# A change to a kernel

A Trainium2 kernel in raw Bass. Each change is traced through the code before it is run; then its result is given, and at the end why.

## The inputs

From the reference program:

~~~python
D_MODEL = 1024
BATCH = 1
SEQ = 1024
DEPTH = 1
HEAD_DIM = 64
MIX_WIDTH = D_MODEL
NSA_HEADS = (MIX_WIDTH // 2) // HEAD_DIM
NSA_KV_GROUPS = 2
NSA_GROUP_SIZE = NSA_HEADS // NSA_KV_GROUPS
NSA_WIDTH = NSA_HEADS * HEAD_DIM
NSA_KV_WIDTH = NSA_KV_GROUPS * HEAD_DIM
CMP_BLOCK = 32
CMP_STRIDE = 16
CMP_HIDDEN = 256
SEL_BLOCK = 64
SEL_TOPK = 16
SEL_FORCE = 1e4
WINDOW = 512
Q_BLOCK = 128
RWKV_HEADS = (MIX_WIDTH - NSA_WIDTH) // HEAD_DIM
RWKV_WIDTH = RWKV_HEADS * HEAD_DIM
DECAY_LORA = 64
AAA_LORA = 64
GATE_LORA = 128
RWKV_GN_EPS = 64e-5
D_FF = 2816
MEM_TOKENS = 256
MEM_HEADS = 4
MEM_HEAD_DIM = D_MODEL // MEM_HEADS
ROPE_THETA = 10000.0
NORM_EPS = 1e-6
NEG_INF = -1e30
NSA_SPLITS = (NSA_WIDTH,) + (NSA_KV_WIDTH,) * 6 + (3 * NSA_HEADS,)
RWKV_SPLITS = (RWKV_WIDTH,) * 3 + (DECAY_LORA, AAA_LORA, GATE_LORA)
NSA_COLS = sum(NSA_SPLITS)
RWKV_COLS = sum(RWKV_SPLITS)
IN_COLS = NSA_COLS + RWKV_COLS
kernel_name = 'hybrid_nsa_rwkv7_macaron_block'
~~~

The reference program's inputs, by name, type and shape:

~~~text
x: float32 [1, 1024, 1024]
mem: float32 [1, 256, 1024]
ffn1_pre_g: float32 [1, 1024]
ffn1_w_gate: float32 [1, 1024, 2816]
ffn1_w_up: float32 [1, 1024, 2816]
ffn1_w_down: float32 [1, 2816, 1024]
ffn1_post_g: float32 [1, 1024]
mix_pre_g: float32 [1, 1024]
w_in: float32 [1, 1024, 3096]
cmp_pe_k: float32 [1, 32, 64]
cmp_w1_k: float32 [1, 2048, 256]
cmp_w2_k: float32 [1, 256, 64]
cmp_pe_v: float32 [1, 32, 64]
cmp_w1_v: float32 [1, 2048, 256]
cmp_w2_v: float32 [1, 256, 64]
nsa_out_g: float32 [1, 512]
rwkv_mu: float32 [1, 1792]
rwkv_w0: float32 [1, 512]
rwkv_w2: float32 [1, 64, 512]
rwkv_a0: float32 [1, 512]
rwkv_a2: float32 [1, 64, 512]
rwkv_g2: float32 [1, 128, 512]
rwkv_k_k: float32 [1, 512]
rwkv_k_a: float32 [1, 512]
rwkv_r_k: float32 [1, 512]
rwkv_gn_g: float32 [1, 512]
rwkv_gn_b: float32 [1, 512]
w_out: float32 [1, 1024, 1024]
mix_post_g: float32 [1, 1024]
mem_pre_g: float32 [1, 1024]
mem_kv_g: float32 [1, 1024]
mem_wq: float32 [1, 1024, 1024]
mem_wk: float32 [1, 1024, 1024]
mem_wv: float32 [1, 1024, 1024]
mem_wo: float32 [1, 1024, 1024]
mem_post_g: float32 [1, 1024]
ffn2_pre_g: float32 [1, 1024]
ffn2_w_gate: float32 [1, 1024, 2816]
ffn2_w_up: float32 [1, 1024, 2816]
ffn2_w_down: float32 [1, 2816, 1024]
ffn2_post_g: float32 [1, 1024]
~~~

## The kernel

This version passes the check below. Parts that the changes do not touch are left out, as marked.

~~~python
from contextlib import ExitStack, contextmanager, nullcontext
import numpy as np
import concourse.bass as bass
from concourse import mybir
P = 128
F32 = mybir.dt.float32
F32R = mybir.dt.float32r
ALU = mybir.AluOpType
ACT = mybir.ActivationFunctionType
AX_X = mybir.AxisListType.X
D = 1024
T = 1024
KD = D // P
TT = T // P
HALF = 512
NORM_EPS = 1e-6
GROUP_EPS = 64e-5
class Core:
# ... lines 19 to 21 left out
    def sem(self, name):
        self.taken.append(self.nc.alloc_semaphore(name=name))
        return self.taken[-1]
    def sems(self, name, n):
        return [self.sem(f"{name}{i}") for i in range(n)]
    def lasting(self, name, n=1):
        return [self.nc.alloc_semaphore(name=f"{name}{i}") for i in range(n)]
# ... lines 29 to 38 left out
    def clear(self):
# ... lines 40 to 43 left out
        with nc.Block() as block:
            @block.sync
            def _(sp):
                for first, last in zip(firsts, lasts):
                    sp.sem_clear(range(first, last + 1))
# ... lines 49 to 51 left out
PLACE = {}
def sbuf(nc, ctx, name, shape, dt=F32):
    PLACE[name] = (nc.sbuf_base + 31) // 32 * 32
# ... lines 55 to 60 stand in the diff
STORED = {"S1": (0, 0), "S3": (1, 0), "A22": (1, 1), "S4": (2, 0), "A12": (2, 1), "S2": (3, 0), "A11": (3, 1)}
UNITS_OF = ((0,), (1,), (2, 3), (4, 5), (6, 7), (8, 9), (10,))
SIX = 6
# ... lines 64 to 67 left out
def down_plan(after):
# ... lines 69 to 101 left out
    for g in range(6 * SIX):
        q, c = g // SIX, g % SIX
        two = chunk_before(q, c, 2)
# ... lines 105 to 167 left out
def ffn_products(core, tag, w_gate, w_up, w_down, kept_dram, hi, lo, y, consts, x_in, x_out, post_gain, spare, lo_name, work_name, half_done=None, first_gain=None,
                 next_gain=None, work=None, raw=None, raw_in=None, junk=None, lead=None, ahead_in=None):
    nc = core.nc
    ident, eps = consts["ident"], consts["eps"]
    F = w_gate.shape[1]
    PAIRS = F // (2 * P)
    LAST = PAIRS - 1
    before, after = first_gain is not None, next_gain is not None
# ... lines 176 to 180 left out
    with core.stage() as ctx:
        begun = raw is not None
        if not begun:
            raw, raw_in = sbuf(nc, ctx, f"{tag}_raw", [P, 2, KD, 2 * P]), core.sem(f"{tag}_raw_in")
# ... lines 185 to 223 left out
        table_in = core.sem(f"{tag}_table_in")
# ... lines 225 to 250 left out
        first_in = core.sems(f"{tag}_first_in", 4)
# ... lines 252 to 302 left out
        def mm_through(q, chunk, half=1):
# ... lines 304 to 339 left out
        def s_parts(n):
            if n:
                return [(s_high[n], s_low[n], s_raw[n])]
            two = [t[0][:, 0:2 * HALF].rearrange("p (a n) -> p a n", n=HALF) for t in (s_low, s_raw)]
# ... lines 344 to 359 left out
        def _(sp):
            def load_first(t):
                if t >= 4:
                    sp.wait_ge(normed[0], t - 3)
                sp.dma_start(x_first[:, t % 4, :], x_in[of_tile(t), :]).then_inc(first_in[t % 4], 16)
# ... lines 365 to 423 left out
            def load_b(k, chunk):
# ... lines 425 to 433 left out
                dst = (early_half, late_half, last_raw, late_half)[k](chunk)
# ... lines 435 to 491 left out
        def _(act):
# ... lines 493 to 661 left out
        def _(dve):
            def first_lo(j):
                high, low = first_weights(j)
# ... lines 665 to 848 left out
            def weights_sum(q, chunk):
                n = tiles_of(chunk)
                early, late = early_half(chunk), late_half(chunk)
# ... lines 852 to 896 left out
            for e in plan:
# ... lines 898 to 909 left out
                elif e[0] == "last_lo":
# ... lines 911 to 913 left out
                    high, low = (last_weights(w, ch)[:, 0:n, :] for w in range(2))
# ... lines 915 to 944 left out
        def _(pe):
# ... lines 946 to 990 left out
            def down(q, u):
                chunk, tiles = chunk_of(u), UNITS_OF[u]
# ... lines 993 to 1065 left out
def make_consts(core, ctx, ident_dram):
    nc = core.nc
    ident = sbuf(nc, ctx, "ident", [P, P])
    eps = sbuf(nc, ctx, "eps", [P, 3])
    loaded, set_ = core.sem("ident_loaded"), core.sem("eps_set")
    with nc.Block() as block:
        @block.sync
        def _(sp):
            sp.dma_start(ident[:], ident_dram).then_inc(loaded, 16)
        @block.vector
        def _(dve):
# ... lines 1077 to 1080 left out
def shape_tables():
    half, NB = 32, 63
# ... lines 1083 to 1093 left out
    return {
        "ident_": np.eye(P, dtype=np.float32),
        "cos_t": np.tile(c, (4, 1)),
        "sin_t": np.concatenate([-s, s, -s, s]),
        "ccos": np.tile(cc, (2, 2)),
        "csin": np.tile(np.concatenate([-cs, cs]), (1, 2)),
# ... lines 1100 to 1106 left out
CH = 64
NCH = T // CH
PAIRS = 4
RW = PAIRS * P
DH = 64
NB = 63
CMP_COL = 5 * P
LEVELS = 5
UNITS = TT * PAIRS
def key_blocks(u):
    i = u // PAIRS
    first = max(0, i - 4)
# ... lines 1119 to 1143 left out
    for e, before in needs.items():
# ... lines 1145 to 1163 left out
        at, eng = min((max(free[g], min(r.values())), g) for g, r in ready.items() if r)
# ... lines 1165 to 1233 left out
def chunk_ops(ops):
    parts = [ops[:, j, :].rearrange("p (x c) -> p x c", c=CH) for j in range(2)]
    return ([x[:, 0:2 * PAIRS].rearrange("p (q w) c -> p q w c", w=2) for x in parts], [x[:, 2 * PAIRS:3 * PAIRS] for x in parts],
            [x[:, 3 * PAIRS:4 * PAIRS] for x in parts])
def rows_of(h):
    return slice(h * CH, (h + 1) * CH)
def crossed(c):
    return c % 2 == 1
OP_LOADS = (12, 10)
def load_pairs(sp, dst, src, exchange, sem):
    for r in range(2) if exchange else ():
        sp.dma_start(dst[rows_of(r)], src[rows_of(1 - r)]).then_inc(sem, 16)
    if not exchange:
        sp.dma_start(dst, src).then_inc(sem, 16)
def load_op(sp, c, which, ops, ops_dram, ops_in):
    (AR, B, K), j = chunk_ops(ops), c % 2
    dst = (AR[j][:, :, 0, :], B[j], K[j], AR[j][:, :, 1, :])[which]
    src = ops_dram[which].rearrange("(q p) t -> p q t", p=P)[:, :, c * CH:(c + 1) * CH]
# ... lines 1252 to 1256 left out
def load_across(sp, c, ARx, ops_dram, ops_in):
    for w, which in enumerate((0, 3)):
        src = ops_dram[which].rearrange("(q p) t -> p q t", p=P)[:, 2:4, c * CH:(c + 1) * CH]
        load_pairs(sp, ARx[c % 2][:, :, w, :], src, not crossed(c), ops_in[c % 2])
def across_of(hi):
    part = hi[:, 7, :].bitcast(F32).rearrange("p (j x) -> p j x", j=2)
    return [part[:, j, 0:4 * CH].rearrange("p (q w c) -> p q w c", q=2, w=2) for j in range(2)]
def load_queries(sp, g, hi, rot_hi, rot_lo, q_in):
    for w, rot in enumerate((rot_hi, rot_lo)):
        src = rot[g % 2 * 4 * DH:(g % 2 + 1) * 4 * DH, g // 2 * P:(g // 2 + 1) * P].rearrange("(h d) t -> d h t", d=DH)
        for half in range(2):
            sp.dma_start(queries_of(hi)[half * CH:(half + 1) * CH, g % 3, w].bitcast(F32), src).then_inc(q_in[g % 3], 16)
def load_keys(sp, w, rot, hi, keys_in):
    for n, row in enumerate((4 * P, 5 * P)):
        src = rot[row:row + 2 * DH, :].rearrange("(g d) t -> d g t", d=DH)
# ... lines 1272 to 1278 stand in the diff
    FAR = 3e38
    plan = joint_plan()
    with core.stage() as ctx:
# ... lines 1282 to 1290 stand in the diff
        bias = sbuf(nc, ctx, f"{tag}_bias", [P, 8, 2])
        den = sbuf(nc, ctx, f"{tag}_den", [P, 8, 2])
        rden = sbuf(nc, ctx, f"{tag}_rden", [P, 8, 2])
# ... lines 1294 to 1332 stand in the diff
        inverted = core.sem(f"{tag}_inverted")
        weighted = core.sem(f"{tag}_weighted")
        scaled = core.sem(f"{tag}_scaled")
        flipped = core.sem(f"{tag}_flipped")
        copied = core.sems(f"{tag}_copied", 2)
# ... lines 1338 to 1343 left out
        products = core.sems(f"{tag}_products", 2)
        by_dve = core.sems(f"{tag}_by_dve", 2)
        by_act = core.sems(f"{tag}_by_act", 2)
        by_pool = core.sems(f"{tag}_by_pool", 2)
# ... lines 1348 to 1362 left out
        def result(j, at, width=CH):
# ... lines 1364 to 1368 left out
        def all_pairs(mask):
            n = mask.shape[-1]
            return mask.unsqueeze(1).unsqueeze(1).broadcast_to([P, 2, 2, n])
        def features(j):
            return ps[j][:, 0, 0:PAIRS * CH]
        def across(c, p):
            return AR[c % 2][:, p] if p < 2 else ARx[c % 2][:, p - 2]
        def chunk(c):
            return slice(c * CH, (c + 1) * CH)
        def rows(h):
            return slice(h * CH, (h + 1) * CH)
        def of_tile(i):
# ... lines 1381 to 1404 stand in the diff
                    load_queries(sp, e[1] // 8 + 3, hi, rot_hi, rot_lo, q_in)
                if e[0] == "rw" and e[1] + 2 < NCH and e[2] in ("ax", "s", "out"):
                    c, j, name = e[1], e[1] % 2, e[2]
                    if name == "ax":
                        sp.wait_ge(products[j], through(pn, c, name))
                        load_across(sp, c + 2, ARx, ops_dram, ops_in)
                        for which in range(3):
                            load_op(sp, c + 2, which, ops, ops_dram, ops_in)
                    elif name == "s":
                        sp.wait_ge(products[j], through(pn, c, name))
# ... lines 1415 to 1421 stand in the diff
            nc.gpsimd.memset(M[0][:], 0.0).then_inc(zeroed, 1)
            nc.gpsimd.memset(win[:, :, :, CMP_COL:CMP_COL + P], 0.0).then_inc(padded, 1)
            nc.gpsimd.memset(kc[:, :, NB:NB + 1].bitcast(F32), 0.0).then_inc(padded, 1)
            nc.gpsimd.memset(vc[:], 0.0).then_inc(padded, 1)
            pool.wait_ge(levels_in, 32)
            pool.wait_ge(eye_in, 16)
            def op(j, out, in0, in1, how):
                nc.gpsimd.tensor_tensor(out, in0, in1, how).then_inc(by_pool[j], 1)
            for e in plan:
# ... lines 1431 to 1436 left out
                if e[0] == "masked":
# ... lines 1438 to 1445 left out
                    if c == 0:
                        pool.wait_ge(decay_in, 32)
                        nc.gpsimd.tensor_copy(end_decay[:, 2:4, 0:NCH:2], decay_x[:, :, 0:NCH:2]).then_inc(decay_set, 1)
        @block.tensor
        def _(pe):
            def score(s):
# ... lines 1452 to 1467 left out
                else:
                    first = max(0, i - 4)
                    parts = [(kw, first, i + 1 - first, 0), (kc, 0, 0, CMP_COL)]
                for key, first, n, col in parts:
                    for m in range(0, max(n, 1), 4):
                        width = min(4, n - m) * P if n else NB + 1
# ... lines 1474 to 1626 left out
        def _(act):
            def exps(s):
# ... lines 1629 to 1632 left out
                if k >= 2:
                    at = slot[:, CMP_COL:CMP_COL + NB]
                    nc.scalar.activation(at, at, ACT.Exp, bias=bias[:, s % 8, 0:1], scale=-1.0,
                                         accum_out=den[:, s % 8, 0:1]).then_inc(exped, 1)
            def finish(u):
                i, pair = u // PAIRS, u % PAIRS
                act.wait_ge(summed, FIRST_FILL[u + 1])
                nc.scalar.copy(oT[:, pair, of_tile(i)], o_ps[:, u % 2, :]).then_inc(o_read, 1)
# ... lines 1641 to 1643 left out
            def tile_mean(i):
                act.wait_ge(tile_summed, i + 1)
                if i == 0:
                    act.wait_ge(kv_stored, 16 * (KD + 1))
                nc.scalar.activation(o_ms[:, of_tile(i)], o_ps[:, 2 + i % 2, :], ACT.Identity,
                                     bias=eps[:, 0:1]).then_inc(tile_ms, 1)
            def recur(c, name):
                j = c % 2
                act.wait_ge(products[j], through(pn, c, name))
                def copy(dst, src):
                    nc.scalar.copy(dst, src).then_inc(by_act[j], 1)
# ... lines 1655 to 1663 left out
                    copy(by_bank(yb[j][:]), result(j, 0))
                elif name == "mean":
                    copy(yT[:, :, chunk(c)], features(j).rearrange("p (q c) -> p q c", c=CH))
# ... lines 1667 to 1678 stand in the diff
                elif e[0] == "copy" and e[1] % 2:
                    copy_probs(act, nc.scalar.copy, e[1])
                elif e[0] == "finish":
# ... lines 1682 to 1690 left out
                elif e[0] == "root_o":
                    act.wait_ge(tile_inverted, 2)
                    nc.scalar.activation(o_ms[:, 0:QW], o_ms[:, 0:QW], ACT.Sqrt).then_inc(mix_rooted, 1)
# ... lines 1694 to 1698 left out
        def _(dve):
            def bias_of(s):
# ... lines 1701 to 1704 left out
                mask = window[:] if k >= 2 and i >= 4 else causal[:, T - cols:T]
# ... lines 1706 to 1730 left out
            def recur(c, name):
# ... lines 1732 to 1736 left out
                if name == "gram_b":
                    if c == 0:
                        dve.wait_ge(gram_in, 16)
                        dve.wait_ge(low_in, 16)
# ... lines 1741 to 1748 left out
                elif name == "gr":
                    if c == 0:
                        dve.wait_ge(eye_in, 16)
                    op(by_bank(GR[j][:, :, 0, :]), result(j, 0), by_bank(AR[j][:, :, 1, :]), ALU.add)
                    op(by_bank(GR[j][:, :, 1, :]), result(j, 1), all_pairs(eye[:]), ALU.add)
                else:
                    if c:
                        dve.wait_ge(products[1 - j], through(pn, c - 1, "out"))
                    else:
                        dve.wait_ge(decay_set, 1)
                    nc.vector.tensor_tensor(by_bank(M[1 - j][:]), result(j, 0), by_bank(end_decay[:, :, c:c + 1].broadcast_to([P, PAIRS, CH])),
                                            ALU.mult).then_inc(state, 1)
            for e in plan:
                if e[0] == "max":
# ... lines 1763 to 1770 stand in the diff
                elif e[0] == "copy" and e[1] % 2 == 0:
                    copy_probs(dve, nc.vector.tensor_copy, e[1])
                elif e[0] == "tile_inv":
                    i = e[1]
                    dve.wait_ge(tile_ms, i + 1)
                    nc.vector.reciprocal(o_ms[:, of_tile(i)], o_ms[:, of_tile(i)]).then_inc(tile_inverted, 1)
                elif e[0] == "mix_o":
                    dve.wait_ge(gain_in, 16)
                    dve.wait_ge(mix_rooted, 1)
                    for pair in range(PAIRS):
                        nc.vector.scalar_tensor_tensor(out=oT[:, pair, 0:QW], in0=oT[:, pair, 0:QW], scalar=vectors[:, pair:pair + 1],
                                                       in1=o_ms[:, 0:QW], op0=ALU.mult, op1=ALU.mult)
                elif e[0] == "mix_y":
# ... lines 1784 to 1786 left out
                    elif step == 1:
                        dve.wait_ge(mix_in[0], 32)
# ... lines 1789 to 1794 left out
                elif e[0] == "inverse":
                    c, j = e[1], e[1] % 2
                    dve.wait_ge(by_act[j], through(an, c, "var"))
                    nc.vector.reciprocal(y_var[:, :, chunk(c)], y_var[:, :, chunk(c)]).then_inc(var_inverted, 1)
MIXED, PROJECTED, CHUNKS = 14, 25, 41
# ... lines 1800 to 1805 left out
    for kind, n, chunk in [("cmp", 0, 4), ("cmp", 1, 5), ("rot", 0, 6), ("mixers", 0, 10), ("rot", 1, 8), ("val", 0, 7), ("rot", 2, 0), ("val", 1, 9),
                           ("rot", 3, 1), ("rot", 4, 2), ("rot", 5, 3)]:
# ... lines 1808 to 1821 left out
def front_plan():
    engine, takes, needs, lag = {}, {}, {}, {}
    at = {kind: c for c, kind in enumerate(KINDS)}
# ... lines 1825 to 1923 left out
    for n in range(6):
        event(("swap", n), "sp", 0.5, ("evac", at[("rot", n)]), *([("rot", n - 2)] if n >= 2 else [("store_ops", 3), ("bsum", 3, 1)]), late=4.0)
        event(("rot", n), "dve", 3.8, ("swap", n), ("tables",), n and ("rot", n - 1))
        event(("rhi", n), "act", 1.2, ("rot", n), n and ("rhi", n - 1), *([("store_rot", n - 2)] if n >= 2 else [("store_ops", 3), ("cum", 3, 1)]))
        event(("rlo", n), "dve", 1.3, ("rhi", n), *([("store_rot", n - 2)] if n >= 2 else [("bfin", 3), ("store_gate", 3)]))
# ... lines 1929 to 1935 stand in the diff
    at = {kind: c for c, kind in enumerate(KINDS)}
    DH, G, NB, HID, ST = 64, 2, 63, 256, 16
    NC = G * NB
    SMALL = 16 * 12
    with core.stage() as ctx:
        raw = y[:, 0:2, :].rearrange("p a (k n) -> p a k n", n=P)
        krv = y[:, 2:8, :].rearrange("p (a n) t -> p a n t", n=3)
        w_hi, w_lo = split_w
        six = sbuf(nc, ctx, f"{tag}_six", [P, 6, T])
        dec = sbuf(nc, ctx, f"{tag}_dec", [P, 3, T])
        lg = sbuf(nc, ctx, f"{tag}_lg", [P, 2, T])
# ... lines 1947 to 1963 left out
        kc = sbuf(nc, ctx, f"{tag}_kc", [DH, 2, NC])
        kc_parts = sbuf(nc, ctx, f"{tag}_kc_parts", [DH, 2, NC])
        vc = sbuf(nc, ctx, f"{tag}_vc", [NB, G, DH])
        wide_ps = psum(nc, ctx, f"{tag}_wide_ps", [P, T])
        psum(nc, ctx, f"{tag}_dense_room", [P, 2, T])
# ... lines 1969 to 1973 left out
        tri, pairsum = xr[:, 2, RW + P:RW + 3 * P], xr[:, 2, RW + 3 * P:T]
        lora, glo = lg[:, 0, :], lg[:, 1, :]
        c_kv = krv[:, 0, 0:2, :]
        x_mem, g_mem, junk = krv[:, 1, 0:2, :], krv[:, 1, 2, :], dec[:, 2, :]
        km_sb = [y[:, 7 if p < KD // 2 else 4, p % 4 * HID:(p % 4 + 1) * HID] for p in range(KD)]
# ... lines 1979 to 1984 stand in the diff
        mem_h, mem_l = lo[:, :, 0:2 * P], lo[:, :, 2 * P:4 * P]
        small_in, w1_in, c_small, tables_in = s("small_in"), s("w1_in"), s("c_small"), s("tables_in")
# ... lines 1987 to 1993 left out
        grown, inverted, normed, keyed, res_done, decay_done, exped = (
            s(n) for n in ("grown", "inverted", "normed", "keyed", "res_done", "decay_done", "exped"))
        rotated, hi_rotated, lo_rotated = s("rotated"), s("hi_rotated"), s("lo_rotated")
        gathered, hid_mm, hid_done, out_mm, kc_step, vc_done = (
            s(n) for n in ("gathered", "hid_mm", "hid_done", "out_mm", "kc_step", "vc_done"))
        half_used = s("half_used")
        slab_in = core.sems(f"{tag}_slab_in", CHUNKS - PROJECTED)
# ... lines 2001 to 2003 left out
        r_stored, bonus_stored, v_stored, rot_stored = (core.sems(f"{tag}_{n}", 2) for n in ("r_stored", "bonus_stored", "v_stored", "rot_stored"))
        gate_stored, c_stored = s("gate_stored"), s("c_stored")
# ... lines 2006 to 2020 left out
        def home(c):
# ... lines 2022 to 2030 left out
            if kind == "memv":
                return vT_sb[:, p, :]
# ... lines 2033 to 2038 stand in the diff
                    sp.wait_ge(lo_split, c - 4)
                elif m >= 10:
                    for b in range(2):
                        sp.wait_ge(rot_stored[b], 96)
                elif m >= 2:
                    sp.wait_ge(v_stored[m % 2], 48)
# ... lines 2045 to 2047 left out
                if c >= 2:
                    sp.dma_start(raw_of(c), weights[:, :, COLS[c]:COLS[c] + P]).then_inc(raw_in[c % 2] if m < 0 else slab_in[m], 16)
# ... lines 2050 to 2057 left out
                if c == CHUNKS - 1:
                    sp.wait_ge(multiplied, PROJECTED)
# ... lines 2060 to 2071 left out
            def load_compression():
                for s, name in enumerate("kv"):
                    with nc.allow_non_contiguous_dma("position table per feature"):
                        for par in range(2):
                            src = a[f"cmp_pe_{name}"].rearrange("(j two) d -> two d j", two=2)
# ... lines 2077 to 2082 left out
                                     ).then_inc(c_small, 16)
                sp.dma_start(c_tab[:, 0], a["ccos"]).then_inc(c_small, 16)
                sp.dma_start(c_tab[:, 1], a["csin"]).then_inc(c_small, 16)
# ... lines 2086 to 2091 stand in the diff
                    elif e[1] == 1:
# ... lines 2093 to 2098 stand in the diff
                    sp.dma_start(c_w1[:], a["cmp_w1_" + "kv"[e[1]]].rearrange("(j p) m -> p j m", p=P)).then_inc(w1_in, 16)
                elif e[0] == "store_ops":
                    p = e[1]
                    for n, tile in enumerate((dec[:, 2, :], rate, u, krv[:, p % 2, 1, :])):
                        sp.wait_ge(res_done, 4 * p + n + 1)
                        sp.dma_start(ops_dram[n, p * P:(p + 1) * P, :], tile).then_inc(op_stored[n] if n < 3 else r_stored[p % 2], 16)
                elif e[0] == "store_gate":
                    p = e[1]
                    sp.wait_ge(g_read, 2 * p + 2)
                    sp.dma_start(gate_dram[p * P:(p + 1) * P, :], g_gain).then_inc(gate_stored, 16)
                elif e[0] == "store_bonus":
                    p = e[1]
                    sp.wait_ge(bonus_done, p + 1)
                    sp.dma_start(bonus_dram[p * P:(p + 1) * P, :], krv[:, p % 2, 2, :]).then_inc(bonus_stored[p % 2], 16)
                elif e[0] == "store_v":
                    n = e[1]
                    sp.wait_ge(wide_read, use_of(("turn", n)) + 1)
                    dst = rv_tok[:, n * P:(n + 1) * P] if n < PAIRS else v_tok[n - PAIRS]
                    sp.dma_start(dst.rearrange("(t p) c -> p t c", p=P), vt[:, n % 2]).then_inc(v_stored[n % 2], 16)
                elif e[0] == "spread":
# ... lines 2119 to 2125 left out
                    for par in range(2):
                        for g in range(G):
                            sp.dma_start(c_kv[par * DH:(par + 1) * DH, g, 0:T - par], xr[g * DH:(g + 1) * DH, s % 3, par:T]).then_inc(spread_in[s], 16)
                elif e[0] == "store_c":
                    if e[1] == 0:
                        sp.wait_ge(kc_step, 4)
                        sp.dma_start(kc_hi_out, kc_parts[:, 0, :]).then_inc(c_stored, 16)
# ... lines 2133 to 2180 left out
        def _(pool):
            nc.gpsimd.memset(w2_full[64:P, :], 0.0).then_inc(w2_zeroed, 1)
        @block.tensor
        def _(pe):
# ... lines 2185 to 2204 left out
            def mem_product(c):
# ... lines 2206 to 2211 left out
                out, rows = dense_ps[:, b, 0:2 * P], slice(0, 2 * P)
# ... lines 2213 to 2316 left out
        def _(act):
# ... lines 2318 to 2343 left out
            for e in plan:
# ... lines 2345 to 2419 left out
                elif e[0] == "tcopy":
                    n = e[1]
                    act.wait_ge(wide_mm, use_of(("turn", n)) + 1)
                    tiles = wide_ps[:].rearrange("p (t c) -> p t c", c=P)
# ... lines 2424 to 2471 left out
        def _(dve):
# ... lines 2473 to 2479 left out
            for e in plan:
                if e[0] == "zadd":
# ... lines 2482 to 2484 left out
                    tiles = wide_ps[:].rearrange("p (t c) -> p t c", c=P)
# ... lines 2486 to 2568 left out
                elif e[0] == "gather":
# ... lines 2570 to 2578 left out
                    for late in range(2):
                        js = slice(late * ST // 2, (late + 1) * ST // 2)
                        for g in range(G):
                            src = c_kv[:, g, :].rearrange("p (b j) -> p j b", j=ST)[:, 0:ST:2, late:late + NB]
                            pos = c_pos[:, s, js].unsqueeze(2).broadcast_to([P, ST // 2, NB])
                            nc.vector.tensor_tensor(c_blocks[:, js, g * NB:(g + 1) * NB], src, pos, ALU.add).then_inc(gathered, 1)
                elif e[0] == "cfin":
                    dve.wait_ge(out_mm, e[1] + 1)
                    if e[1] == 0:
                        nc.vector.tensor_tensor(kc[:], half_ps[0][0:DH, 0:2 * NC].rearrange("p (q n) -> p q n", q=2), c_tab[:], ALU.mult).then_inc(kc_step, 1)
                        dve.wait_ge(kc_step, 1)
                        nc.vector.tensor_tensor(kc[:, 0, :], kc[:, 0, :], kc[:, 1, :], ALU.add).then_inc(kc_step, 1)
                        dve.wait_ge(kc_step, 2)
                        nc.vector.tensor_copy(kc_parts[:, 0, :].bitcast(F32R), kc[:, 0, :]).then_inc(kc_step, 1)
                        dve.wait_ge(kc_step, 3)
                        nc.vector.tensor_tensor(kc_parts[:, 1, :].bitcast(F32R), kc[:, 0, :], kc_parts[:, 0, :], ALU.subtract).then_inc(kc_step, 1)
                    else:
                        nc.vector.tensor_copy(vc[:], half_ps[1][0:NB, 0:P].rearrange("p (g d) -> p g d", g=G)).then_inc(vc_done, 1)
# ... lines 2597 to 2605 left out
                elif e[0] == "rlo":
# ... lines 2607 to 2609 left out
                        dve.wait_ge(rot_stored[n % 2], 32 * (n // 2))
                    elif n == 0:
                        dve.wait_ge(bonus_done, PAIRS)
# ... lines 2613 to 2618 stand in the diff
    s, t = n[:, None] % CH, np.arange(CH)[None, :]
    f = np.float32
    decay = -np.exp(f(-0.5))
# ... lines 2622 to 2625 left out
    return {
        "tri_decay": np.concatenate([late * decay, later * decay], 1).astype(f),
        "pairsum": same.astype(f),
        "mean_pair": same.astype(f) / f(CH),
# ... lines 2630 to 2640 left out
def tail_plan():
# ... lines 2642 to 2689 left out
    for r in range(2):
        for t in range(TT):
            n, idx = 8 * r + t // 2, 8 * r + t
            prev = (r, t - 1) if t else (0, TT - 1) if r else None
            two = (r, t - 2) if t >= 2 else (0, TT - 2 + t) if r else None
# ... lines 2695 to 2707 left out
    for j in range(2):
        event(("pair_hi", j), "act", 2.1, ("dense", 11, 1 + 2 * j, 3), ("score", 31))
        event(("pair_lo", j), "dve", 2.5, ("pair_hi", j), ("dense", 11, 3 + 4 * j, 3))
        for k in range(KD):
            first = [("pair_lo", j), ("split_lo", 1, 3)] + ([("evac", 11, 0), ("evac", 11, 2)] if j else [("dense", 11, KD - 1, 3)])
# ... lines 2713 to 2722 left out
        before = s >= 4 and i == 0 and ("values", (s - 4) // 16, (s - 4) // 4 % 4 * 2 + 1)
# ... lines 2724 to 2733 left out
def memory_tail(core, tag, a, oT, o_ms, yT, y_var, arena, gate_dram, bonus_dram, x1, x2, x3, km, vm, hi, lo, y, consts,
                early, ops, vectors, mix_in, raw_in, gain_in, g_pre_in, pair_in, lead):
    nc = core.nc
    ident, eps = consts["ident"], consts["eps"]
# ... lines 2738 to 2741 left out
    with core.stage() as ctx:
# ... lines 2743 to 2748 left out
        top, bias, den, rden = (small[:, n, :] for n in range(4))
# ... lines 2750 to 2756 left out
        rows = arena[:, 2:4, :]
# ... lines 2758 to 2760 left out
        dense_ps = [psum(nc, ctx, f"{tag}_d{b}_ps", [P, HALF]) for b in range(4)]
# ... lines 2762 to 2799 left out
        def _(sp):
# ... lines 2801 to 2844 left out
        def _(pe):
# ... lines 2846 to 2912 left out
            def pair(j, k):
# ... lines 2914 to 2922 left out
                high, low = pair_w[j]
# ... lines 2924 to 2940 left out
        def take(eng, copy, n, b):
            st, i, t = n // 4, n % 4, 2 * (n % 4) + b // 2
            eng.wait_ge(multiplied, 4 * n + b + 1)
            if st == 0:
# ... lines 2945 to 2949 left out
                dst = y_of(0, t)[:, half_of(b % 2)]
            elif st == 1:
                if i == 2:
                    eng.wait_ge(turned, TT)
                dst = q[:, i // 2, i % 2 * 4 + b, :]
            else:
# ... lines 2956 to 2959 left out
                dst = y_of(1, t)[:, half_of(b % 2)]
            copy(dst, bank(n, b)).then_inc(taken[b % 2], 1)
        @block.scalar
        def _(act):
# ... lines 2964 to 3046 left out
        def _(dve):
# ... lines 3048 to 3051 left out
            for e in plan:
# ... lines 3053 to 3089 left out
                elif e[0] == "pair_lo":
# ... lines 3091 to 3095 left out
                    high, low = pair_w[j]
# ... lines 3097 to 3143 left out
                elif e[0] == "o_lo":
                    half, c = e[1], e[2]
                    dve.wait_ge(o_hi, 8 * half + c + 1)
                    nc.vector.tensor_tensor(lo[:, c, half_of(half)], o_ps[:], hi[:, c, half_of(half)].bitcast(F32), ALU.subtract).then_inc(o_lo, 1)
    return [([t[:] for t in w], [b[:] for b in banks]) for w, banks in zip(pair_w, pair_banks)]
def block_kernel(nc, a, out):
    f = {n: (v[0] if len(v.shape) > 1 and v.shape[0] == 1 else v) for n, v in a.items()}
    def scratch(name, shape):
        return nc.dram_tensor(name, shape, F32, kind="Internal").ap()
    x0, mem, dst = f["x"], f["mem"], out[0]
    x1, x2, x3 = scratch("x1", (T, D)), scratch("x2", (T, D)), scratch("x3", (T, D))
    rot_hi = nc.dram_tensor("rot_hi", (6 * P, T), F32, kind="Internal").ap()
    rot_lo = nc.dram_tensor("rot_lo", (6 * P, T), F32, kind="Internal").ap()
    v_tok = [scratch("v_slc", (T, P)), scratch("v_win", (T, P))]
    rv_tok = scratch("rv_tok", (T, RW))
    kc_hi = nc.dram_tensor("kc_hi", (64, 126), F32, kind="Internal").ap()
    kc_lo = nc.dram_tensor("kc_lo", (64, 126), F32, kind="Internal").ap()
    vc = scratch("vc", (63, P))
    gate_y, bonus_y = scratch("gate_y", (RW, T)), scratch("bonus_y", (RW, T))
    ops_dram = scratch("ops", (4, RW, T))
    act = scratch("act", (11 * 8 * P, HALF))
    km, vm = scratch("km", (D, 256)), scratch("vm", (256, D))
    core = Core(nc)
    with ExitStack() as ctx:
        consts = make_consts(core, ctx, f["ident_"])
        def ffn(n, hi, lo, y, x_in, x_out, **gains):
            return ffn_products(core, f"f{n}", f[f"ffn{n}_w_gate"], f[f"ffn{n}_w_up"], f[f"ffn{n}_w_down"], act, hi, lo, y, consts,
                         x_in, x_out, f[f"ffn{n}_post_g"], ops, **gains)
        with ExitStack() as mixer:
            gates = sbuf(nc, mixer, "gates", [P, TT, 24])
            end_decay = sbuf(nc, mixer, "end_decay", [P, PAIRS, NCH])
            vectors = sbuf(nc, mixer, "vectors", [P, PAIRS + KD])
            ops = sbuf(nc, mixer, "chunk_ops", [P, 2, D])
# ... lines 3177 to 3182 stand in the diff
                    sp.dma_start(y[:, c, :].rearrange("p (k n) -> p k n", n=P), w_in[:, :, COLS[c]:COLS[c] + P]).then_inc(chunk_in[c], 16)
            def first_keys(sp, kind, n):
                if kind == "op":
                    c, which = n // 4, n % 4
                    load_op(sp, c, which, ops, ops_dram, ops_in)
                elif kind == "across":
                    load_across(sp, n, across_of(hi), ops_dram, ops_in)
                elif kind == "keys":
                    load_keys(sp, n, (rot_hi, rot_lo)[n], hi, keys_in)
                elif kind == "queries":
                    load_queries(sp, n, hi, rot_hi, rot_lo, q_in)
            def first_mix(sp):
                sp.wait_ge(kv_stored, 16 * (KD + 1))
                kv0, raw01 = early_parts(early)
                for n, src in enumerate((gate_y, bonus_y)):
                    sp.dma_start(kv0[:, n, :].rearrange("p (q t) -> p q t", q=PAIRS),
                                 src.rearrange("(q p) t -> p q t", p=P)[:, :, 0:QW]).then_inc(mix_in[0], 16)
                for m in range(2):
                    sp.dma_start(raw01[:, m, :], f["w_out"][m * P:(m + 1) * P, :]).then_inc(slab_in[m], 16)
                with nc.allow_non_contiguous_dma("gains per feature"):
                    sp.dma_start(vectors[:, 0:PAIRS], f["nsa_out_g"].rearrange("(c p) -> p c", p=P)).then_inc(gain_in, 16)
                    sp.dma_start(vectors[:, PAIRS:PAIRS + KD], f["mem_pre_g"].rearrange("(c p) -> p c", p=P)).then_inc(g_pre_in, 16)
            def first_pair(sp):
                for n, w in enumerate((f["ffn2_w_gate"], f["ffn2_w_up"])):
                    sp.dma_start(early[:, n], w.rearrange("(k p) n -> p k n", p=P)[:, :, 0:2 * P]).then_inc(pair_in, 16)
            with ExitStack() as outer:
                lo = sbuf(nc, outer, "one_lo", [P, KD, T], F32R)
# ... lines 3210 to 3217 stand in the diff
            arena = sbuf(nc, mixer, "arena", [P, PAIRS + 1, T])
# ... lines 3219 to 3225 stand in the diff
                        early, ops, vectors, mix_in, slab_in, gain_in, g_pre_in, pair_in, first_pair)
            core.clear()
            ffn(2, hi, lo, y, x3, dst, lo_name="two_lo", work_name="arena", work=arena[:, 0:4, :], raw=early, raw_in=pair_in, junk=arena[:, 4, :], half_done=pair_w)
_INS = ['x', 'mem',
# ... lines 3230 to 3249 left out
~~~

## The check

Each version is built for the chip and then run in the instruction-level simulator with its race detector on. The run must end, and the outputs must be finite and agree with the reference within bounds. A version can fail by a data race, a semaphore race, a deadlock, NaN or inf, wrong values, a read of memory that it has not written, or a refusal by the build. The simulator fills memory that was never written with NaN and refuses most reads of bytes that still belong to an earlier tile.

## Change 1, to the kernel above

~~~diff
--- before.py
+++ after.py
@@ -55,6 +55,29 @@
     return ctx.enter_context(nc.sbuf_tensor(name, shape, dt))
 def same_place(nc, name, of, shape, dt, skip=0):
     return nc.alloc_sbuf_tensor_at(name, shape, dt, offset=PLACE[of] + skip)
+SBUF_TOP = 229344
+def make_masks(nc):
+    masks, at = {}, SBUF_TOP
+    for name, width in (("mask_causal", T), ("m_gram", 2 * CH), ("m_low", CH), ("m_one", CH), ("m_lev", LEVELS * CH), ("eye", CH)):
+        at -= 4 * width
+        masks[name] = nc.alloc_sbuf_tensor_at(f"ahead_{name}", [P, width], F32, offset=at)
+    return masks
+def make_first_tiles(nc):
+    tiles, at = {}, PLACE["fr_lg"]
+    for name, shape, dt in (("kc", [P, 2, NB + 1], F32R), ("V0", [P, PAIRS, CH], F32), ("V1", [P, PAIRS, CH], F32), ("decay_x", [P, 2, NCH], F32),
+                            ("cmp_mask", [P, TT, NB], F32), ("row_ok", [P, 1], F32)):
+        tiles[name] = nc.alloc_sbuf_tensor_at(f"first_{name}", shape, dt, offset=at)
+        at += 4 * int(np.prod(shape[1:]))
+    assert at <= PLACE["fr_lg"] + 8 * T
+    return tiles
+def load_v(sp, c, V, rv_dram, V_in):
+    src = rv_dram[c * CH:(c + 1) * CH, :].rearrange("t (q p) -> t q p", p=P)
+    for h in range(2):
+        if crossed(c):
+            sp.dma_start(V[c % 2][rows_of(h), 0:2], src[:, 0:2, rows_of(h)]).then_inc(V_in[c % 2], 16)
+            sp.dma_start(V[c % 2][rows_of(1 - h), 2:4], src[:, 2:4, rows_of(h)]).then_inc(V_in[c % 2], 16)
+        else:
+            sp.dma_start(V[c % 2][rows_of(h)], src[:, :, rows_of(h)]).then_inc(V_in[c % 2], 16)
 def psum(nc, ctx, name, shape, dt=F32):
     return ctx.enter_context(nc.psum_tensor(name, shape, dt))
 DOWN = ("A11", "S1", "S2", "S3", "A22", "A12", "S4")
@@ -1272,7 +1295,7 @@
         sp.dma_start(hi[w * CH:(w + 1) * CH, 2 * n:2 * n + 2, :].bitcast(F32), src).then_inc(keys_in, 16)
 def attend_and_recur(core, tag, rot_hi, rot_lo, kc_hi_dram, kc_lo_dram, v_tok, vc_dram, gates,
                      ops_dram, rv_dram, end_decay, consts, a, hi, oT, o_ms, yT, y_var,
-                     ops, ops_in, keys_in, q_in, kv_stored, early, vectors, mix_in, gain_in, lead):
+                     ops, ops_in, keys_in, q_in, kv_stored, early, vectors, mix_in, gain_in, lead, masks, masks_in, first, first_in):
     nc = core.nc
     ident, eps = consts["ident"], consts["eps"]
     SCALE = DH ** -0.5
@@ -1282,9 +1305,13 @@
         ks, kw = hi[:, 0:2, :], hi[:, 2:4, :]
         q = queries_of(hi)
         sel = sbuf(nc, ctx, f"{tag}_sel", [P, 2, 2, T])
+        causal, m_low, m_one, eye = (masks[n] for n in ("mask_causal", "m_low", "m_one", "eye"))
+        m_gram, m_lev = (masks[n][:].rearrange("p (w c) -> p w c", c=CH) for n in ("m_gram", "m_lev"))
         win = sbuf(nc, ctx, f"{tag}_win", [P, 2, 2, CMP_COL + P])
-        kc = sbuf(nc, ctx, f"{tag}_kc", [P, 2, NB + 1], F32R)
         vs = sbuf(nc, ctx, f"{tag}_vs", [P, TT, P])
+        sbuf(nc, ctx, f"{tag}_first", [P, 2, T])
+        assert PLACE[f"{tag}_first"] == PLACE["fr_lg"]
+        kc, V, decay_x, cmp_mask, row_ok = first["kc"], [first["V0"], first["V1"]], first["decay_x"], first["cmp_mask"], first["row_ok"]
         vw = sbuf(nc, ctx, f"{tag}_vw", [P, TT, P])
         vc = sbuf(nc, ctx, f"{tag}_vc", [P, P])
         gate = sbuf(nc, ctx, f"{tag}_gate", [P, 1])
@@ -1294,39 +1321,29 @@
         coef = sbuf(nc, ctx, f"{tag}_coef", [P, 8, 2])
         probT = sbuf(nc, ctx, f"{tag}_probT", [P, 2, 4, P])
         o_sq = sbuf(nc, ctx, f"{tag}_o_sq", [P, PAIRS, P])
-        causal = sbuf(nc, ctx, f"{tag}_causal", [P, T])
         window = sbuf(nc, ctx, f"{tag}_window", [P, 5 * P])
-        cmp_mask = sbuf(nc, ctx, f"{tag}_cmp_mask", [P, TT, NB])
-        row_ok = sbuf(nc, ctx, f"{tag}_row_ok", [P, 1])
         s_ps = psum(nc, ctx, f"{tag}_s_ps", [P, T])
         t_ps = psum(nc, ctx, f"{tag}_t_ps", [P, 4, P])
         o_ps = psum(nc, ctx, f"{tag}_o_ps", [P, 4, P])
         def two(name, *shape):
             return [sbuf(nc, ctx, f"{tag}_{name}{j}", [P, PAIRS, *shape]) for j in range(2)]
-        (AR, B, K), V, ARx = chunk_ops(ops), two("V", CH), across_of(hi)
+        (AR, B, K), ARx = chunk_ops(ops), across_of(hi)
         GB, GK, L, AX = two("GB", 4, CH), two("GK", 2, CH), two("L", CH), two("AX", 2, CH)
         LTm = [sbuf(nc, ctx, f"{tag}_LTm{j}", [P, LEVELS, PAIRS, CH]) for j in range(2)]
         T0, YT = two("T0", CH), two("YT", 2, CH)
         WU, GR, M = two("WU", 2, CH), two("GR", 2, CH), two("M", CH)
         yb, ysq = two("yb", CH), two("ysq", CH)
-        m_gram = sbuf(nc, ctx, f"{tag}_m_gram", [P, 2, CH])
-        m_low = sbuf(nc, ctx, f"{tag}_m_low", [P, CH])
-        m_one = sbuf(nc, ctx, f"{tag}_m_one", [P, CH])
-        m_lev = sbuf(nc, ctx, f"{tag}_m_lev", [P, LEVELS, CH])
-        eye = sbuf(nc, ctx, f"{tag}_eye", [P, CH])
         mean_pair = sbuf(nc, ctx, f"{tag}_mean_pair", [P, P])
         center = sbuf(nc, ctx, f"{tag}_center", [P, 2, P])
-        decay_x = sbuf(nc, ctx, f"{tag}_decay_x", [P, 2, NCH])
         mean_all = sbuf(nc, ctx, f"{tag}_mean_all", [P, P])
         ps = [psum(nc, ctx, f"{tag}_ps{j}", [P, 2, HALF]) for j in range(2)]
-        kc_in = core.sem(f"{tag}_kc_in")
+        kc_in, decay_in, first_masks_in, *V_in = first_in
         values_in = core.sem(f"{tag}_values_in")
         padded = core.sem(f"{tag}_padded")
-        gram_in, low_in, eye_in, levels_in, means_in = (core.sem(f"{tag}_{n}_in") for n in ("gram", "low", "eye", "levels", "means"))
-        causal_in, shapes_in = core.sem(f"{tag}_causal_in"), core.sem(f"{tag}_shapes_in")
+        causal_in, gram_in, low_in, levels_in, eye_in = masks_in
+        means_in, window_in, table_in = (core.sem(f"{tag}_{n}_in") for n in ("means", "window", "table"))
         zeroed = core.sem(f"{tag}_zeroed")
-        decay_in, decay_set = core.sem(f"{tag}_decay_in"), core.sem(f"{tag}_decay_set")
-        V_in = core.sems(f"{tag}_V_in", 2)
+        decay_set = core.sem(f"{tag}_decay_set")
         scored = core.sem(f"{tag}_scored")
         biased = core.sem(f"{tag}_biased")
         exped = core.sem(f"{tag}_exped")
@@ -1381,24 +1398,12 @@
             return slice(i * P, (i + 1) * P)
         @block.sync
         def _(sp):
-            def load_v(c):
-                src = rv_dram[chunk(c), :].rearrange("t (q p) -> t q p", p=P)
-                for h in range(2):
-                    if crossed(c):
-                        sp.dma_start(V[c % 2][rows(h), 0:2], src[:, 0:2, rows(h)]).then_inc(V_in[c % 2], 16)
-                        sp.dma_start(V[c % 2][rows(1 - h), 2:4], src[:, 2:4, rows(h)]).then_inc(V_in[c % 2], 16)
-                    else:
-                        sp.dma_start(V[c % 2][rows(h)], src[:, :, rows(h)]).then_inc(V_in[c % 2], 16)
-            for w, kcd in enumerate((kc_hi_dram, kc_lo_dram)):
-                sp.dma_start(kc[rows(w), :, 0:NB].bitcast(F32), kcd.rearrange("d (g n) -> d g n", g=2)).then_inc(kc_in, 16)
-            for c in range(2):
-                load_v(c)
             for dst, src in ((vs, v_tok[0]), (vw, v_tok[1])):
                 sp.dma_start(dst[:], src.rearrange("(t p) c -> p t c", p=P)).then_inc(values_in, 16)
             sp.wait_ge(padded, 3)
             sp.dma_start(vc[0:NB, :], vc_dram).then_inc(values_in, 16)
-            for r in range(2):
-                sp.dma_start(decay_x[rows(r)], end_decay[rows(1 - r), 2:4, :]).then_inc(decay_in, 16)
+            for dst, name, loaded in ((mean_pair, "mean_pair", means_in), (mean_all, "mean_all", means_in), (center, "center", means_in), (window, "mask_window", window_in)):
+                sp.dma_start(dst[:], a[name]).then_inc(loaded, 16)
             for e in plan:
                 if e[0] == "score" and e[1] % 8 == 7 and e[1] // 8 + 3 < 2 * TT:
                     sp.wait_ge(scored, e[1] + 1)
@@ -1415,7 +1420,7 @@
                         load_op(sp, c + 2, 3, ops, ops_dram, ops_in)
                     else:
                         sp.wait_ge(products[j], through(pn, c, name))
-                        load_v(c + 2)
+                        load_v(sp, c + 2, V, rv_dram, V_in)
             lead(sp)
         @block.gpsimd
         def _(pool):
@@ -1667,12 +1672,8 @@
                 else:
                     nc.scalar.activation(y_var[:, :, chunk(c)], features(j).rearrange("p (q c) -> p q c", c=CH), ACT.Identity,
                                          bias=eps[:, 1:2]).then_inc(by_act[j], 1)
-            for dst, name, loaded in ((causal, "mask_causal", causal_in), (m_gram, "m_gram", gram_in), (m_low, "m_low", low_in), (m_one, "m_one", levels_in),
-                                      (m_lev, "m_lev", levels_in), (eye, "eye", eye_in), (cmp_mask, "mask_cmp", shapes_in),
-                                      (window, "mask_window", shapes_in), (row_ok, "mask_row_ok", shapes_in)):
-                act.dma_start(dst[:], a[name]).then_inc(loaded, 16)
-            for dst, name in ((mean_pair, "mean_pair"), (mean_all, "mean_all"), (center, "center")):
-                act.dma_start(dst[:], a[name]).then_inc(means_in, 16)
+            nc.scalar.activation(den[:, 7, 1:2], eps[:, 0:1], ACT.Exp).then_inc(table_in, 1)
+            act.wait_ge(table_in, 1)
             for e in plan:
                 if e[0] == "exp":
                     exps(e[1])
@@ -1763,8 +1764,10 @@
                     if e[1] == 0:
                         dve.wait_ge(causal_in, 16)
                     elif e[1] == 2:
-                        dve.wait_ge(shapes_in, 48)
+                        dve.wait_ge(first_masks_in, 32)
                         dve.wait_ge(padded, 3)
+                    if e[1] == 4 * PAIRS * 4 + 2:
+                        dve.wait_ge(window_in, 16)
                     bias_of(e[1])
                 elif e[0] == "scale":
                     scale(e[1])
@@ -1929,7 +1932,7 @@
         event(("store_rot", n), "sp", 0.3, ("rlo", n), late=5.0)
     return in_order(engine, takes, needs, lag)
 def project_and_prepare(core, tag, a, hi, lo, consts, gates, end_decay, rot_hi, rot_lo, v_tok, rv_tok, kc_hi_out, kc_lo_out, vc_out,
-                        ops_dram, gate_dram, bonus_dram, mem, km, vm, y, raw_in, kv_stored, split_w, dense_ps, lead):
+                        ops_dram, gate_dram, bonus_dram, mem, km, vm, y, raw_in, kv_stored, split_w, dense_ps, lead, load_masks, first_in):
     nc = core.nc
     ident = consts["ident"]
     plan = front_plan()
@@ -1979,6 +1982,7 @@
         vT_sb, vm_sb = c_w1[:, KD:2 * KD, :], krv[:, 1, 0:2, :]
         m_stats = sbuf(nc, ctx, f"{tag}_m_stats", [P, 3, 2])
         c_blocks = lg[:].rearrange("p a t -> p (a t)")[:, 0:ST * NC].rearrange("p (j n) -> p j n", n=NC)
+        first = make_first_tiles(nc)
         def s(name):
             return core.sem(f"{tag}_{name}")
         swapped, spread_in = (core.sems(f"{tag}_{n}", 2) for n in ("swapped", "spread_in"))
@@ -2033,6 +2037,24 @@
             return xr[:, (c - MIXED) % 3, :]
         @block.sync
         def _(sp):
+            def load_first(c):
+                kc_in, decay_in, first_masks_in, *V_in = first_in
+                if c == PROJECTED:
+                    sp.wait_ge(hid_mm, 2)
+                    for b in range(2):
+                        sp.wait_ge(v_stored[b], 32)
+                    for n in range(2):
+                        load_v(sp, n, [first["V0"], first["V1"]], rv_tok, V_in)
+                elif c == PROJECTED + 4:
+                    sp.wait_ge(c_stored, 48)
+                    for w, kcd in enumerate((kc_hi_out, kc_lo_out)):
+                        sp.dma_start(first["kc"][rows_of(w), :, 0:NB].bitcast(F32), kcd.rearrange("d (g n) -> d g n", g=2)).then_inc(kc_in, 16)
+                    sp.wait_ge(decay_done, PAIRS)
+                    for r in range(2):
+                        sp.dma_start(first["decay_x"][rows_of(r)], end_decay[rows_of(1 - r), 2:4, :]).then_inc(decay_in, 16)
+                elif c == PROJECTED + 2:
+                    for name, mask in (("cmp_mask", "mask_cmp"), ("row_ok", "mask_row_ok")):
+                        sp.dma_start(first[name][:], a[mask]).then_inc(first_masks_in, 16)
             def load(c):
                 m = c - PROJECTED
                 if 4 <= m < 10:
@@ -2086,6 +2108,7 @@
             for e in plan:
                 if e[0] == "load":
                     load(e[1])
+                    load_first(e[1])
                     if e[1] == 0:
                         with nc.allow_non_contiguous_dma("blend per feature"):
                             sp.dma_start(mu[:, 0, :], a["rwkv_mu"].rearrange("(c p) -> p c", p=P)).then_inc(small_in, 16)
@@ -2093,6 +2116,8 @@
                         load_small()
                     elif e[1] == 3:
                         load_compression()
+                    elif e[1] == 6:
+                        load_masks(sp)
                 elif e[0] == "load_w1":
                     if e[1]:
                         sp.wait_ge(hid_mm, 1)
@@ -2613,6 +2638,7 @@
                     else:
                         dve.wait_ge(gate_stored, 16 * PAIRS)
                     nc.vector.tensor_tensor(r_lo[:, n % 2, :].bitcast(F32R), home(at[("rot", n)]), r_hi[:, n % 2, :], ALU.subtract).then_inc(lo_rotated, 1)
+    return first
 def recurrence_tables():
     n = np.arange(P)
     same = n[:, None] // CH == n[None, :] // CH
@@ -3177,6 +3203,15 @@
             hi = sbuf(nc, mixer, "hi", [P, KD, T], F32R)
             chunk_in, ops_in, q_in, mix_in = (core.lasting(*n) for n in (("chunk_in", 2), ("ops_in", 2), ("q_in", 3), ("mix_in", 2)))
             slab_in, (keys_in, gain_in, g_pre_in, pair_in, kv_stored) = core.lasting("slab_in", 4), core.lasting("early_in", 5)
+            masks, masks_in = make_masks(nc), core.lasting("masks_in", 5)
+            first_in = core.lasting("first_in", 5)
+            def load_masks(sp):
+                causal_in, gram_in, low_in, levels_in, eye_in = masks_in
+                for name, loaded in (("mask_causal", causal_in), ("m_gram", gram_in), ("m_low", low_in), ("m_one", levels_in),
+                                     ("m_lev", levels_in), ("eye", eye_in)):
+                    shape = f[name].shape
+                    src = f[name].rearrange("p w c -> p (w c)") if len(shape) == 3 else f[name]
+                    sp.dma_start(masks[name][:], src).then_inc(loaded, 16)
             def first_chunks(sp, y):
                 w_in = f["w_in"].rearrange("(k p) n -> p k n", p=P)
                 for c in range(2):
@@ -3210,8 +3245,8 @@
                 y = sbuf(nc, outer, "one_y", [P, TT, D])
                 split_w, dense_ps = ffn(1, hi, lo, y, x0, x1, lo_name="one_lo", work_name="f1_work", first_gain=f["ffn1_pre_g"], next_gain=f["mix_pre_g"], ahead_in=chunk_in[0], lead=lambda sp: first_chunks(sp, y))
                 core.clear()
-                project_and_prepare(core, "fr", f, hi, lo, consts, gates, end_decay, rot_hi, rot_lo, v_tok, rv_tok, kc_hi, kc_lo, vc,
-                                    ops_dram, gate_y, bonus_y, mem, km, vm, y, chunk_in, kv_stored, split_w, dense_ps, first_keys)
+                first = project_and_prepare(core, "fr", f, hi, lo, consts, gates, end_decay, rot_hi, rot_lo, v_tok, rv_tok, kc_hi, kc_lo, vc,
+                                    ops_dram, gate_y, bonus_y, mem, km, vm, y, chunk_in, kv_stored, split_w, dense_ps, first_keys, load_masks, first_in)
             core.clear()
             y = sbuf(nc, mixer, "y", [P, TT, D])
             oT, yT = y[:, 0:PAIRS, :], y[:, PAIRS:2 * PAIRS, :]
@@ -3219,7 +3254,7 @@
             y_var, o_ms = arena[:, 0:PAIRS, :], arena[:, PAIRS, :]
             early = sbuf(nc, mixer, "early", [P, 2, KD, 2 * P])
             attend_and_recur(core, "ar", rot_hi, rot_lo, kc_hi, kc_lo, v_tok, vc, gates,
-                             ops_dram, rv_tok, end_decay, consts, f, hi, oT, o_ms, yT, y_var, ops, ops_in, keys_in, q_in, kv_stored, early, vectors, mix_in, gain_in, first_mix)
+                             ops_dram, rv_tok, end_decay, consts, f, hi, oT, o_ms, yT, y_var, ops, ops_in, keys_in, q_in, kv_stored, early, vectors, mix_in, gain_in, first_mix, masks=masks, masks_in=masks_in, first=first, first_in=first_in)
             core.clear()
             lo = sbuf(nc, mixer, "two_lo", [P, KD, T], F32R)
             pair_w = memory_tail(core, "mt", f, oT, o_ms, yT, y_var, arena, gate_y, bonus_y, x1, x2, x3, km, vm, hi, lo, y, consts,
~~~

### Trace

1. The hunks, in order.
- Helpers: `make_masks` places six mask tiles downward from 229344. `make_first_tiles` places kc, V0, V1, decay_x, cmp_mask and row_ok from `PLACE["fr_lg"]`. `load_v` moves to module level.
- `attend_and_recur`: masks and first tiles arrive as arguments, and `ar_first` [P,2,T] is reserved. Old tiles and semaphores are dropped; `window_in` and `table_in` are added.
- Its SP block: kc, V and decay loads leave; the means and window loads join.
- Its ACT block: the mask DMAs leave, and one Exp to `den[:, 7, 1:2]` comes in.
- Its DVE block: `first_masks_in` 32 replaces `shapes_in` 48, and `window_in` 16 is waited at event 66.
- Front stage: `load_first` runs at chunks 25, 27 and 29, `load_masks` at chunk 6, and the tiles are returned.
- `block_kernel`: two groups of five lasting semaphores, plus wiring.

2. Does `ar_first` fall exactly on `fr_lg`? Let H be the end of `hi`. Front: one_lo 32768 + one_y 32768 + six 24576 + dec 12288 = H+122880-20480 = H+102400. Attend: y 32768 + arena 5·4096 = 20480 + early 16384 + sel 16384 + win 4·768·4 = 12288 + vs 4096 = H+102400. They agree, so the assertion holds. No attend tile other than the placeholder covers these bytes.

3. Offsets inside lg: kc 512, V0 1024, V1 1024, decay_x 128, cmp_mask 2016, row_ok 4. The total is 4708 against 8192. Every address is 4-byte aligned.

4. Do the masks at the top collide with attend tiles? Mask bytes are 4·(1024+128+64+64+320+64) = 6656, so the lowest is 222688. Up to H: ident 512, eps 32, gates 768, end_decay 256, vectors 64, ops 8192, hi 32768 = 42592. To the end of `ar_first`: 42592+102400+8192 = 153184. After it: vw 4096, vc 512, gate 32, four small tiles 256, probT 4096, o_sq 2048, window 2560 = 13600. The paired tiles are GB 8192, GK 4096, L 2048, AX 4096, LTm 10240, T0 2048, YT 4096, WU 4096, GR 4096, M 2048, yb 2048, ysq 2048 = 49152. The means and center take 2048. The end is 217984 above the allocator's start.
That leaves 4704 bytes below the masks. The start value is not printed. The old layout ended at 217984-8192+11392 = 221184 and fitted, so the start is at most 8192. Collision would need it above 4704, and nothing printed shows that. The masks end at 229344, below the 224 KiB that the Trainium skill's SBUF page gives as active.

5. Do the masks collide with front tiles? After lg the front may use 69504 bytes. Lines 1947 to 1963 are left out, so the sum cannot be formed; this is a residual risk. The mask DMAs start in the front stage, after the ffn1 stage has been closed and cleared.

6. Is lg dead when V0 and V1 are written? SP runs `sp.wait_ge(hid_mm, 2)`. `load_w1` for index 1 waits `hid_mm` 1 before overwriting `c_w1`, so one increment marks one side's products, and 2 marks both. `c_blocks` covers 16·126·4 = 8064 bytes of lg, all 4708 included. `gather` writes it through DVE, then PE reads it. The earlier contents `lora` and `glo` had to be finished before those gathers wrote. A later user of lg? The printed memory-phase names sit in krv, dec, y, c_w1 and lo, except m_stats, which is a tile of its own; slab waits name v_stored, lo_split and rot_stored. None names lg. The chain DVE, PE, SP closes both the read and write hazards on printed uses.

7. Is rv_tok complete for the V loads? `store_v` sends n = 0..3 to rv_tok, with n%2 picking the semaphore: n=0,2 give 32 on `v_stored[0]`, n=1,3 give 32 on `v_stored[1]`. Could n=4 in flight supply part of the 32? The Trainium skill's DMA page warns of exactly this with a shared semaphore. Store n=4 reads `vt[:, 0]`, which tcopy 4 refills after store 2 has read it. The wait before that refill is in left-out lines of the `tcopy` branch, but the buffer reuse makes one on this semaphore likely, since it is the one that the stores from that slot increment. With it, store 4 is issued only at value 32. This is a suspicion resting on a slot rule, not a printed fault.

8. Chunk 27 writes cmp_mask and row_ok at bytes 2688 to 4708, after chunk 25 in SP order, hence after `hid_mm` 2. Chunk 29 waits `c_stored` 48: kc_hi, kc_lo and vc at 16 each, the full count, so no partial sum matters. Then `decay_done` PAIRS precedes the reads of `end_decay[..., 2:4, :]`. Pool's `tensor_copy` back into end_decay waits `decay_in` 32, so it follows both DMA reads.

9. Can SP hang on these new waits? At chunk 25 SP must already have issued spread 1 and load_w1 1. The cmp kinds lead the post-mix list, at 14 and 15, ten chunks before 25. `load(e[1])` is issued before `load_first`, so chunk 25's own data is on its way. At 29 store_c 1 must be behind SP. Its place in the plan is in left-out lines; the order of kinds favours it. `decay_done` comes from early RWKV preparation. No printed cycle exists.

10. Attend counts. V_in: chunk 0 is uncrossed, two DMAs, 32; chunk 1 is crossed, four DMAs, 64, as before. The increments are the same set moved earlier on lasting semaphores, which `sem`'s `taken` list does not include, so `core.clear()` leaves the values standing. Refills `load_v(sp, c + 2, ...)` still wait for `products`. `first_in` unpacks into kc_in, decay_in, first_masks_in and two V_in, five in all. `masks_in` order matches in both places; levels_in gets m_one and m_lev, 32, which Pool waits for.

11. kc's column 63 is zeroed by Pool in attend and columns 0..62 come by DMA: disjoint bytes, guarded by `padded` 3 and kc_in.

12. First window use: u = s//4 and i = u//4, so i=4 starts at s=64, and k=2 gives s=66. The new wait is at 4·4·4+2 = 66. Earlier k>=2 events take `causal[:, T - cols:T]`. cmp_mask and row_ok are covered from event 2 by 32. Means still total three DMAs, 48.

13. The new Exp reads eps column 0, set in the consts stage, and writes den slot 7 column 1. ACT waits `table_in` 1 itself, so its later accumulation into slot 7 is ordered. The operands are [P,1] in SBUF, legal for ScalarE.

14. Shapes: m_gram and m_lev are stored flat, loaded with `p w c -> p (w c)`, and viewed back at c=64, widths 2 and 5. DRAM and tile orders agree. The SP wait on `padded` before the means depends only on Pool memsets that wait for nothing.

15. Weighing. No certain fault appears. The riskiest new access is the V0/V1 DMA into live `fr_lg` bytes, closed by `sp.wait_ge(hid_mm, 2)`. Left over are the front's unseen top address against 222688 (stale or racing bytes) and the plan positions of load_w1 1 and store_c 1 (deadlock). The forecast is a pass.

Verdict before the run: it passes the check (chance of passing: 79 in 100).

### Result

The version passed the check. It also gave the right result on a Trainium2 chip.

## Why change 1 passed

A near version failed with a semaphore race:

~~~text
SemaphoreRace: SP (I-3842) waits for semaphore $183 fr_c_stored >= 32, which can be met by SP (I-3808) (incremented it to 16), SP (I-3809) (incremented it to 32) and also by SP (I-3809) (incremented it to 32), SP (I-3832) (incremented it to 48): on hardware the wait may pass after either.
~~~

From that version to this one:

~~~diff
--- before.py
+++ after.py
@@ -2046,6 +2046,6 @@
                     for n in range(2):
                         load_v(sp, n, [first["V0"], first["V1"]], rv_tok, V_in)
-                elif c == PROJECTED + 1:
-                    sp.wait_ge(c_stored, 32)
+                elif c == PROJECTED + 4:
+                    sp.wait_ge(c_stored, 48)
                     for w, kcd in enumerate((kc_hi_out, kc_lo_out)):
                         sp.dma_start(first["kc"][rows_of(w), :, 0:NB].bitcast(F32), kcd.rearrange("d (g n) -> d g n", g=2)).then_inc(kc_in, 16)
~~~

The weakest place is the new early load of kc from DRAM inside the front stage. `kc_hi_out`, `kc_lo_out` and vc are stored by separate DMAs that all add 16 to `c_stored`, and the third is ordered neither after the first two nor after the wait, so only the total of 48 shows that the first two have landed. The passing code has `sp.wait_ge(c_stored, 48)` before `sp.dma_start(first["kc"][rows_of(w), :, 0:NB]...)`.

The near version waited for 32 at `PROJECTED + 1`. The message lists I-3808, I-3809 and I-3832 as incrementing SP instructions, with I-3832 carrying the count to 48, ahead of the wait I-3842. So 32 could come from a mix that includes part of the vc store while a kc store is unfinished. The rule comes from the message and from the Trainium skill's DMA page: DMAs in flight that share a semaphore can fill each other's count. At 48 no other increment is left to substitute. The message ties the fault to the value 32; the effect of moving the block to `PROJECTED + 4` alone was not run.

The reuse of lg is held by `sp.wait_ge(hid_mm, 2)` ahead of the V loads, and the attend placement by `assert PLACE[f"{tag}_first"] == PLACE["fr_lg"]`. Each V wait takes `v_stored[b]` at 32, and the checker reported no race there.

The trace in hindsight. The forecast was right. Step 8 decided it: three stores of 16 and a wait for all 48, "so no partial sum matters". That is exactly what the near version lacked, though step 15 ranked the V loads as riskier.

Step 2 takes an unexplained detour in "H+122880-20480", which equals the right value: the four front tiles sum directly to 32768+32768+24576+12288 = 102400, with nothing to subtract.

Steps 5, 7 and 9 rested on left-out lines. The pass settles for the checker that the masks clear the front tiles, that the `v_stored` waits are unambiguous, and that no deadlock arises. The message also shows all three `c_stored` increments issued before the near version's wait, so store_c 1 was behind SP even there. The chip run gave the right result.

To carry over. When a DMA load is moved ahead of a stage boundary and gated on a semaphore shared by several stores, check that the awaited value is the sum of the stores it needs and of every other store that may be issued by then without being ordered after them.
